# A change to a kernel

A Trainium2 kernel in raw Bass. Each change is traced through the code before it is run; then its result is given, and at the end why.

## The inputs

From the reference program:

~~~python
D_MODEL = 1024
BATCH = 1
SEQ = 256
DEPTH = 2
N_A_LAYERS = DEPTH // 2
N_B_LAYERS = DEPTH - N_A_LAYERS
LRU_WIDTH = D_MODEL
LRU_HEADS = 8
LRU_BLOCK = LRU_WIDTH // LRU_HEADS
CONV_WIDTH = 4
LRU_C = 8.0
ATTN_HEADS = 16
ATTN_HEAD_DIM = 64
ATTN_WIDTH = ATTN_HEADS * ATTN_HEAD_DIM
Q_BLOCK = 128
PEER_HEADS = 8
PEER_NKEYS = 128
PEER_EXPERTS = PEER_NKEYS * PEER_NKEYS
PEER_TOPK = 16
PEER_QDIM = 256
PEER_HALF = PEER_QDIM // 2
PEER_CHUNK = 128
PLE_DIM = 256
EPS = 1e-6
DEPTH_2 = 1
D_ATTN = D_MODEL // 2
HEAD_DIM_A = 64
N_HEADS_A = D_ATTN // HEAD_DIM_A
DILATED_PAIRS = ((128, 1), (512, 4), (2048, 16))
D_REC = D_MODEL - D_ATTN
HGRN_EXPAND = 128
N_HEADS_R = D_REC // HGRN_EXPAND
HEAD_DIM_R = D_REC // N_HEADS_R
HGRN_CHUNK = 32
D_FORGET = N_HEADS_R * HGRN_EXPAND
D_IN = 3 * D_ATTN + 2 * D_FORGET + 2 * D_REC
N_EXPERTS = 32
TOP_K = 4
D_FF = D_MODEL
SWIGLU_LIMIT = 7.0
SWIGLU_ALPHA = 1.702
MOE_BLOCK = 128
_drawn_inputs = setup_inputs
def setup_inputs(seed=0):
    out = dict(first_inputs(seed))
    for name, value in second_inputs(seed + 1).items():
        if name != "x":
            out[name + "_2"] = value
    return out
def setup_inputs(seed=0):
    import zlib
    import numpy as np
    out = dict(_drawn_inputs(seed))
    spreads = {}
    factors = {'a_b_r': 5.425,
     'a_b_i': 5.209,
     'norm_ffn': 2.799,
     'norm_ple': 4.641,
     'hgrn_lb_2': 3.028,
     'hgrn_norm_w_2': 2.674,
     'g_post_ffn_2': 3.97,
     'b_router_2': 2.669,
     'b_gu_2': 8.0,
     'b_down_2': 8.0}
    for name, (base, spread) in spreads.items():
        noise = np.random.default_rng([zlib.crc32(name.encode()), seed]).standard_normal(out[name].shape)
        drawn = base * np.exp(spread * noise) if base else spread * noise
        out[name] = __import__('jax').numpy.asarray(drawn.astype(out[name].dtype))
    for name, factor in factors.items():
        out[name] = (out[name] * factor).astype(out[name].dtype)
    return out
~~~

## The kernel

This version passes the check below. Parts that the changes do not touch are left out, as marked.

~~~python
from contextlib import ExitStack
import numpy as np
# ... lines 3 to 8 stand in the diff
ACT = mybir.ActivationFunctionType
AX = mybir.AxisListType
P = 128
T = 256
TT = T // P
D = 1024
KC = D // P
EPS = 1e-6
HEADS = 16
PH = 8
NK = 128
TOPK = 16
E2 = 32
# ... lines 22 to 28 stand in the diff
STREAM = (
    ("a_in", 4, "AA"), ("a_gates", 1, "A" * 8), ("a_out", 2, "DD"),
# ... lines 31 to 35 left out
    ("ada", 12, "DD"), ("mix_in", 7, ("AA", "AA", "AA", "DD", "AA", "AA", "DD")), ("mix_out", 2, "DD"),
    ("moe", 6, ("D", "D", "D", "DAAA", "A", "A")),
# ... lines 38 to 54 stand in the diff
        "ada0", "ada1", "ada2", "ada3", "ada4", "ada5")
# ... lines 56 to 58 left out
def constant_tables():
# ... lines 60 to 75 left out
    iota = np.tile(np.arange(32, dtype=np.float32), (P, 1))
    small = np.concatenate([np.eye(P, dtype=np.float32), np.tile(np.arange(P, dtype=np.float32), (P, 1))], 1)
    late = np.concatenate([mask, tri, one, neg, cnt, rec, reset, iota], 1)
# ... lines 79 to 85 stand in the diff
    with ExitStack() as ctx:
        def sb(name, shape, dt=F32):
            return ctx.enter_context(nc.sbuf_tensor(name, shape, dt))
        def sem(name):
# ... lines 90 to 97 stand in the diff
        vecs = sb("vecs", [P, len(VECS), 8])
        ss = sb("ss", [P, 2])
        ms = sb("ms", [P, 2])
# ... lines 101 to 114 stand in the diff
        cabf = sb("cabf", [P, 2, TOPK])
        tiny = sb("tiny", [P, 16, 8])
# ... lines 117 to 137 stand in the diff
        lru = [region(8448 + 2048 * i, KC, T) for i in range(6)]
        gate_sb = region(2048, TT, D)
# ... lines 140 to 201 left out
        sgm = region(14848, 2, 2, P)
# ... lines 203 to 209 stand in the diff
        x_loaded = sem("x_loaded")
        small_loaded = sem("small_loaded")
        var_ready, std_ready, hs_ready = sem("var_ready"), sem("std_ready"), sem("hs_ready")
        turned, xT_ready = sem("turned"), sem("xT_ready")
        pads_ready, conv_ready, spl_ready = sem("pads_ready"), sem("conv_ready"), sem("spl_ready")
        expl_ready = sem("expl_ready")
        tanh_ready, sqrt_ready, gated_ready = sem("tanh_ready"), sem("sqrt_ready"), sem("gated_ready")
# ... lines 217 to 223 stand in the diff
        o_done, o_taken = sem("o_done"), sem("o_taken")
        cond_sig, cond_ready, diag_ready, row_done, row_taken = (
            sem("cond_sig"), sem("cond_ready"), sem("diag_ready"), sem("row_done"), sem("row_taken"))
        silu_sig, silu_taken = sem("silu_sig"), sem("silu_taken")
        da_done, da_in, da_exp, da_p, da_turned, da_copied, da_o, da_taken = [sem(f"dil_{n}") for n in (
            "scores", "max", "exp", "probs", "turned", "copied", "out", "taken")]
        lb_in, lb_sig, f_ready, logf_ready, b_ready, eb_ready, kd_ready = [sem(f"rec_{n}") for n in (
            "lb_in", "lb_sig", "f", "logf", "b", "exp", "kd")]
        kdt_done, kdt_taken, am_done, am_taken, delta_done, state_ready, ro_done = [sem(f"rec_{n}") for n in (
            "kdt_done", "kdt_taken", "am_done", "am_taken", "delta_done", "state", "out")]
        moe_loaded, logits_done, gexp2_in, gexp2_out, g_ready, gT_done, gT_ready, bd_done, act_ready, sig_ready = [
            sem(f"moe_{n}") for n in ("loaded", "logits", "exp_in", "exp_out", "gates", "gates_turned", "gatesT",
                                      "bias_out", "act", "sigmoid")]
        blocks_ready, first_S, gather0_done, gather0_taken, S_ready, moe_done = [sem(f"moe_{n}") for n in (
            "blocks", "first_onehot", "gather0_done", "gather0_taken", "onehot", "done")]
        member_ready, ranks_done = sem("moe_member"), sem("moe_ranks")
        y_ready, out_stored = sem("y_ready"), sem("out_stored")
        block = ctx.enter_context(nc.Block())
# ... lines 242 to 269 stand in the diff
            load(FIRST["a_gates"], d["a_gates"], words=16 * P)
# ... lines 271 to 279 left out
            n0 = FIRST["moe"]
            w = d["moe"]
            for s in range(RING):
# ... lines 283 to 302 stand in the diff
                    pe.wait_ge(act_took if TILE_ENGINE[m - 3] == "A" else dve_took, TILE_NTH[m - 3])
            def features(stage, s, rhs, free=bank_free, extra=0, n=None):
                n = FIRST[stage] + s if n is None else n
                w = slot_in(n, extra).rearrange("p (k f) -> p k f", k=KC)
                m = ENDS[n] - 2
                for t in range(2):
                    free(m + t)
                    for f in range(2):
                        c = (2 * t + f) * P
                        for k in range(KC):
                            mm = pe.matmul(psum[:, (m + t) % 3, f * T:(f + 1) * T], w[:, k, c:c + P], rhs[:, k, :],
                                           start=(k == 0), stop=(k == KC - 1))
                    mm.then_inc(tile_done, 1)
            def tokens(stage, s, lhs, free=bank_free, extra=0, n=None):
# ... lines 317 to 319 left out
                for t in range(TT):
# ... lines 321 to 324 left out
                    mm.then_inc(tile_done, 1)
            def turn(i, src=hs):
                pe.wait_ge(hs_ready, 2 * (i + 1))
                for b in range(4):
                    for k in range(2):
                        for t in range(TT):
                            c = (2 * b + k) * P
# ... lines 332 to 337 stand in the diff
            for s in range(4):
                features("a_in", s, xT)
# ... lines 340 to 352 left out
            def peer(l, i):
                turn(i)
                pe.wait_ge(xT_ready, 4 * (i + 1) + 4 * l)
# ... lines 356 to 359 left out
                pe.wait_ge(act_took, TILE_NTH[m - 1])
                for g in range(8):
                    bank_free(m + g)
                    for f in range(4):
                        j = 4 * (g % 4) + f
# ... lines 365 to 412 stand in the diff
                for s in range(2):
                    tokens(f"ple_gate{l}", s, xT)
# ... lines 415 to 536 left out
            for c in range(7):
# ... lines 538 to 544 left out
                if c in (2, 6):
                    t = c // 4
                    pe.wait_ge(state_ready, 4 * (c + 1))
                    for a in range(REC_HEADS):
                        o = psum[:, 6 + t, a * P:(a + 1) * P]
                        pe.matmul(o, am[:, a, t, :], vr[:, t, a * P:(a + 1) * P], start=True, stop=False,
                                  skip_group_check=True)
# ... lines 552 to 606 left out
            n0, m0 = FIRST["moe"], tile0("moe")
            n = pe.value_load(blocks[0:1, 0:1], min_val=E2, max_val=2 * E2)
            with pe.Fori(0, n) as i:
                def free(m):
                    j = m - m0
                    if j < 3:
                        pe.wait_ge(act_took, i * 5 + (TILE_NTH[m + 6] - 5))
                    elif TILE_ENGINE[m - 3] == "A":
                        pe.wait_ge(act_took, i * 5 + TILE_NTH[m - 3])
# ... lines 616 to 627 stand in the diff
                        scatter(False)
# ... lines 629 to 632 left out
                mm.then_inc(tile_done, 1)
                free(m0 + 5)
                free(m0 + 6)
                for mm in gather(lambda b: (m0 + 5 + b) % 3):
# ... lines 637 to 647 stand in the diff
            spread(4)
        @block.scalar
        def _(act):
            act.dma_start(small[:], d["small"]).then_inc(small_loaded, 16)
            act.dma_start(vecs[:], d["vecs"]).then_inc(small_loaded, 16)
            def tile_in(m, plus=0):
                act.wait_ge(tile_done, plus + (m + 1))
                return psum[:, m % 3, :]
            def root(i):
                act.wait_ge(var_ready, i + 1)
# ... lines 658 to 663 stand in the diff
            m = tile0("a_in")
            for g in range(4):
                act.activation(gy[:, 2 * g:2 * g + 2, :], two(tile_in(m + g)), ACT.Gelu_apprx_tanh).then_inc(act_took, 1)
            act.wait_ge(pads_ready, 1)
            for g in range(4, 8):
                act.activation(xb[:, 2 * g - 8:2 * g - 6, 3:3 + T], two(tile_in(m + g)), ACT.Copy).then_inc(act_took, 1)
# ... lines 670 to 684 left out
            def peer(l, i):
                root(i)
                m = tile0(f"peer_q{l}")
                for g in range(8):
                    act.activation(qT[:, 2 * g:2 * g + 2, :], two(tile_in(m + g)), ACT.Copy).then_inc(act_took, 1)
                m = tile0(f"peer_keys{l}")
# ... lines 691 to 720 stand in the diff
                m = tile0(f"ple_gate{l}")
                for g in range(4):
                    act.activation(gate_sb[:, g % 2, (g // 2) * 512:(g // 2 + 1) * 512], tile_in(m + g),
                                   ACT.Sigmoid).then_inc(act_took, 1)
# ... lines 725 to 801 left out
            m = tile0("moe")
# ... lines 803 to 818 left out
        def _(dve):
            def tile_in(m, plus=0):
                dve.wait_ge(tile_done, plus + (m + 1))
                return psum[:, m % 3, :]
# ... lines 823 to 838 left out
            def gains(i, gain, gain2=None, shift=None):
                for b in range(4):
# ... lines 841 to 846 left out
                    if shift is None:
                        j.then_inc(xT_ready, 1)
                if gain2 is not None:
                    dve.drain().then_inc(xT_ready, 4)
                if shift is not None:
                    dve.drain()
# ... lines 853 to 858 stand in the diff
            dve.drain()
# ... lines 860 to 925 left out
            def peer(l, i):
# ... lines 927 to 984 stand in the diff
                    dve.tensor_reduce(sums[:, t, :], cval[:, t], AX.X, ALU.add)
# ... lines 986 to 992 left out
                dve.wait_ge(pick_turned, l + 1)
# ... lines 994 to 1007 stand in the diff
                    x = acts[:, :, bass.ds(at, 4)]
# ... lines 1009 to 1015 left out
                for g in range(60, 64):
# ... lines 1017 to 1022 stand in the diff
                        o = h[:, t, c * 512:(c + 1) * 512]
                        dve.tensor_tensor(o, o, psum[:, 4 + 2 * t + c, :], ALU.add)
                dve.drain()
            def ple(l, i):
# ... lines 1027 to 1030 left out
                dve.wait_ge(act_took, TILE_NTH[m - 1])
# ... lines 1032 to 1298 left out
            m = tile0("moe")
# ... lines 1300 to 1333 left out
        def _(pool):
# ... lines 1335 to 1346 left out
def kernel(**inputs):
# ... lines 1348 to 1361 left out
    out["peer_wq"] = np.stack([_columns(w) for w in a["peer_w_q"]])
# ... lines 1363 to 1369 stand in the diff
    out["ple_proj"] = np.ascontiguousarray(
# ... lines 1371 to 1374 left out
    out["bo"] = _columns(a["b_w_o"][0])
# ... lines 1376 to 1385 stand in the diff
    out["br"] = a["b_router_2"]
# ... lines 1387 to 1392 left out
~~~

## The check

Each version is built for the chip and then run in the instruction-level simulator with its race detector on. The run must end, and the outputs must be finite and agree with the reference within bounds. A version can fail by a data race, a semaphore race, a deadlock, NaN or inf, wrong values, a read of memory that it has not written, or a refusal by the build. The simulator fills memory that was never written with NaN and refuses most reads of bytes that still belong to an earlier tile. The race detector takes semaphore waits and drains, with what follows from them, as order. Queue order serves between TensorE's matmuls and transposes, except in the row-tile case below; on another engine it does not order a compute instruction's write after an earlier compute instruction's read, whatever the distance. It also counts as data races, when nothing orders them, two engines on one PSUM bank and 32-partition quadrant, reads included; two matmuls from different row tiles of one tiling mode into one bank and quadrant; and two Pool instructions in which different Q7 cores both read or both write the same 16 partitions, the cores being counted from each operand's start partition. A wait on an engine's compute instruction covers its earlier compute instructions. Most reads of SBUF or PSUM bytes last written under another tensor's name are refused, padding included.

## Change 1, to the kernel above

~~~diff
--- before.py
+++ after.py
@@ -3,6 +3,7 @@
 import concourse.bass as bass
 from concourse import mybir
 F32 = mybir.dt.float32
+F32R = mybir.dt.float32r
 U32 = mybir.dt.uint32
 I32 = mybir.dt.int32
 ALU = mybir.AluOpType
@@ -22,7 +23,10 @@
 DIL_HEADS = 8
 REC_HEADS = 4
 CHUNK = 32
-RING = 3
+RING = 2
+UNIT = 512
+UNITS = 8
+PARTS = 3
 SLOT = 4096
 NEG = -3.0e38
 SC = 0.125
@@ -38,17 +42,19 @@
 )
 BLOCK_TILES = 9
 def stream_plan():
-    first, ends, engine, nth = {}, [], [], []
+    first, ends, engine, nth, unit = {}, [], [], [], {}
     count = {"A": 0, "D": 0, "-": 0}
     for stage, slots, who in STREAM:
         first[stage] = len(ends)
+        if stage.startswith(("peer_u", "peer_v")):
+            unit[stage] = UNITS * 32 * len(unit)
         for s in range(slots):
             for e in (who[s] if isinstance(who, tuple) else who):
                 count[e] += 1
                 engine.append(e)
                 nth.append(count[e])
             ends.append(len(engine))
-    return first, ends, engine, nth
+    return first, ends, engine, nth, unit
 VECS = ("norm_mix0", "norm_mix1", "kv_norm", "norm_ffn0", "norm_ffn1", "norm_ple0", "norm_ple1", "final_norm",
         "conv0", "conv1", "conv2", "conv3", "conv_b", "b_r", "b_i", "lam",
         "g_pre_mix", "g_post_mix", "g_pre_ffn", "g_post_ffn", "mix_norm", "c", "lb",
@@ -79,7 +85,8 @@
     assert late.shape[1] == C_END
     return small, late
 def build(nc, d):
-    FIRST, ENDS, TILE_ENGINE, TILE_NTH = stream_plan()
+    FIRST, ENDS, TILE_ENGINE, TILE_NTH, FIRST_UNIT = stream_plan()
+    SPLIT = {FIRST[k] + s: FIRST_UNIT[k] + UNITS * s for k in FIRST_UNIT for s in range(32)}
     def tile0(stage):
         s = FIRST[stage]
         return ENDS[s - 1] if s else 0
@@ -90,8 +97,21 @@
             return ctx.enter_context(nc.semaphore(name))
         ring = sb("ring", [P, RING, SLOT])
         big = sb("big", [P, 32768])
+        def region(at, *shape):
+            n = int(np.prod(shape))
+            v = big[:, at:at + n]
+            if len(shape) == 2:
+                return v.rearrange("p (a b) -> p a b", a=shape[0])
+            if len(shape) == 3:
+                return v.rearrange("p (a b c) -> p a b c", a=shape[0], b=shape[1])
+            return v
         h = sb("h", [P, TT, D])
-        xT = sb("xT", [P, KC, T])
+        xT = region(20480, KC, T)
+        whi = sb("whi", [P, PARTS, UNIT], F32R)
+        wlo = sb("wlo", [P, PARTS, UNIT], F32R)
+        xhi = sb("xhi", [P, KC * T], F32R)
+        xlo = sb("xlo", [P, KC * T], F32R)
+        zero = sb("zero", [P, P])
         small = sb("small", [P, 2 * P])
         ident = small[:, 0:P]
         iota = small[:, P:2 * P]
@@ -101,14 +121,15 @@
         std = sb("std", [P, 2])
         rstd = sb("rstd", [P, 2])
         pick = sb("pick", [P, 3, TT, P])
-        pickT = sb("pickT", [P, 3, T])
+        scratch = sb("scratch", [P, 3 * T])
+        pickT = scratch[:].rearrange("p (a b) -> p a b", a=3)
         cval = sb("cval", [P, TT, PH, TOPK])
         sv = sb("sv", [P, 2, TOPK])
         si = sb("si", [P, 2, TOPK], U32)
         sif = sb("sif", [P, 2, TOPK])
-        keys_in = sb("keys_in", [P, 2, NK])
-        work = sb("work", [P, TOPK, TOPK])
-        cand = sb("cand", [P, TOPK, TOPK])
+        keys_in = scratch[:, 0:T].rearrange("p (a b) -> p a b", a=2)
+        work = scratch[:, T:2 * T].rearrange("p (a b) -> p a b", a=TOPK)
+        cand = scratch[:, 2 * T:3 * T].rearrange("p (a b) -> p a b", a=TOPK)
         cv = sb("cv", [P, TOPK])
         ci = sb("ci", [P, TOPK], U32)
         cab = sb("cab", [P, 2, TOPK], U32)
@@ -117,21 +138,15 @@
         psum = ctx.enter_context(nc.psum_tensor("psum", [P, 8, 512], F32))
         def V8(name):
             return vecs[:, V[name], :]
-        def region(at, *shape):
-            n = int(np.prod(shape))
-            v = big[:, at:at + n]
-            if len(shape) == 2:
-                return v.rearrange("p (a b) -> p a b", a=shape[0])
-            if len(shape) == 3:
-                return v.rearrange("p (a b c) -> p a b c", a=shape[0], b=shape[1])
-            return v
         hs = region(0, TT, D)
         acts = region(0, NK, T)
         scores = region(112 * T, TT, 16, NK)
         qT = region(96 * T, 16, T)
-        xflat = xT[:].rearrange("p a b -> p (a b)")
-        hot = xflat.rearrange("p (b r k n) -> p b r k n", b=2, r=2, k=4)
-        vstage = xflat.rearrange("p (b c) -> p b c", b=2)
+        xh3, xl3 = (v[:].rearrange("p (k t) -> p k t", k=KC) for v in (xhi, xlo))
+        hot1 = xhi[:, 0:1024].rearrange("p (b k n) -> p b k n", b=2, k=4)
+        hot2 = [v.rearrange("p (b k n) -> p b k n", b=2, k=4) for v in (xhi[:, 1024:2048], xlo[:, 0:1024])]
+        gate_hi = xlo[:, 1024:1024 + T]
+        vhi, vlo = (v[:].rearrange("p (b c) -> p b c", b=2) for v in (xhi, xlo))
         gy = region(2048, KC, T)
         xb = region(4096, KC, T + 3)
         xc = region(4096 + KC * (T + 3), KC, T)
@@ -203,7 +218,12 @@
         lin = region(15360, 2, 2, P)
         row2 = region(16384, D)
         acc = region(18432, TT, D)
-        loaded = [sem(f"slot_loaded{i}") for i in range(RING)]
+        loaded = [sem(f"half_loaded{i}") for i in range(2 * RING)]
+        half_done = sem("half_done")
+        hi_ready, lo_ready = sem("hi_ready"), sem("lo_ready")
+        part_room = sem("part_room")
+        xhi_ready, xlo_ready, vhi_ready, vlo_ready = sem("xhi_ready"), sem("xlo_ready"), sem("vhi_ready"), sem("vlo_ready")
+        hot1_ready = sem("hot1_ready")
         tile_done = sem("tile_done")
         act_took = sem("act_took")
         dve_took = sem("dve_took")
@@ -217,7 +237,7 @@
         topk_done, gexp_in, gexp_out = sem("topk_done"), sem("gexp_in"), sem("gexp_out")
         pick_ready, pick_turned, pickT_ready = sem("pick_ready"), sem("pick_turned"), sem("pickT_ready")
         hot_ready, wmat_done, gated_acts = sem("hot_ready"), sem("wmat_done"), sem("gated_acts")
-        vstage_ready, residual_ready = sem("vstage_ready"), sem("residual_ready")
+        zero_ready = sem("zero_ready")
         p_loaded, late_loaded = sem("p_loaded"), sem("late_loaded")
         z_done, zabs_ready, zlog_ready, lm_ready = sem("z_done"), sem("zabs_ready"), sem("zlog_ready"), sem("lm_ready")
         suffix_done, aexp_in, aexp_out, a_ready = sem("suffix_done"), sem("aexp_in"), sem("aexp_out"), sem("a_ready")
@@ -242,28 +262,35 @@
         @block.sync
         def _(sp):
             sp.dma_start(h[:], d["x"][0].rearrange("(a p) d -> p a d", p=P)).then_inc(x_loaded, 16)
-            def load(n, src, words=SLOT, free_at=None):
-                if n >= RING:
-                    sp.wait_ge(tile_done, ENDS[n - RING] if free_at is None else free_at)
-                sp.dma_start(ring[:, n % RING, 0:words], src).then_inc(loaded[n % RING], 16)
+            def half(n, f, src, words=SLOT):
+                at = f * words // 2
+                sp.dma_start(ring[:, n % RING, at:at + words // 2], src[:, at:at + words // 2]).then_inc(
+                    loaded[2 * (n % RING) + f], 16)
+            def load(n, src, words=SLOT):
+                b = n - RING
+                for f in range(2):
+                    if b in SPLIT:
+                        sp.wait_ge(lo_ready, SPLIT[b] + UNITS // 2 * (f + 1))
+                    elif b >= 0 and f == 0:
+                        sp.wait_ge(tile_done, ENDS[b])
+                    half(n, f, src, words)
             def plain(stage, w):
                 for s in range(w.shape[0]):
                     load(FIRST[stage] + s, w[s])
-            def long(stage, w, slots, body):
-                n0 = FIRST[stage]
+            def experts(stage, w):
+                n0, u0 = FIRST[stage], FIRST_UNIT[stage]
                 for s in range(RING):
                     load(n0 + s, w[s])
-                rolled = (slots - RING) // body * body
-                with sp.Fori(0, rolled // body) as i:
-                    for j in range(body):
-                        load(n0 + RING + j, w[i * body + (RING + j)], free_at=i * (2 * body) + ENDS[n0 + j])
-                for s in range(RING + rolled, slots):
-                    load(n0 + s, w[s])
+                with sp.Fori(0, 15) as i:
+                    for s in range(RING):
+                        for f in range(2):
+                            sp.wait_ge(lo_ready, i * (RING * UNITS) + (u0 + UNITS * s + UNITS // 2 * (f + 1)))
+                            half(n0 + s, f, w[i * RING + (s + RING)])
             def peer(l):
                 plain(f"peer_q{l}", d["peer_wq"][l])
                 load(FIRST[f"peer_keys{l}"], d["keys"][l], words=16 * NK)
-                long(f"peer_u{l}", d["peer_u"][l], 32, RING)
-                long(f"peer_v{l}", d["peer_v"][l], 32, RING)
+                experts(f"peer_u{l}", d["peer_u"][l])
+                experts(f"peer_v{l}", d["peer_v"][l])
                 plain(f"ple_gate{l}", d["ple_gate"][l])
                 load(FIRST[f"ple_proj{l}"], d["ple_proj"][l], words=2 * D)
             plain("a_in", d["a_in"])
@@ -283,20 +310,26 @@
                 load(n0 + s, w[0, s])
             sp.wait_ge(blocks_ready, 1)
             n = sp.value_load(blocks[0:1, 0:1], min_val=E2, max_val=2 * E2)
+            def turn_of(s, i, src):
+                sp.wait_ge(half_done, i * 6 + (s + 7))
+                half(n0 + s, 0, src)
+                sp.wait_ge(tile_done, i * BLOCK_TILES + ENDS[n0 + s])
+                half(n0 + s, 1, src)
             with sp.Fori(0, n - 1) as i:
-                for s in range(RING):
-                    load(n0 + RING + s, w[i % E2, RING + s], free_at=i * BLOCK_TILES + ENDS[n0 + s])
-                for s in range(RING):
-                    load(n0 + 2 * RING + s, w[(i + 1) % E2, s], free_at=i * BLOCK_TILES + ENDS[n0 + RING + s])
-            for s in range(RING):
-                load(n0 + RING + s, w[E2 - 1, RING + s], free_at=(n - 1) * BLOCK_TILES + ENDS[n0 + s])
+                for s in range(4):
+                    turn_of(s, i, w[i % E2, s + 2])
+                for s in range(4, 6):
+                    turn_of(s, i, w[(i + 1) % E2, s - 4])
+            for s in range(4):
+                turn_of(s, n - 1, w[E2 - 1, s + 2])
             sp.wait_ge(y_ready, TT)
             sp.dma_start(d["out"][0].rearrange("(a p) d -> p a d", p=P), hs).then_inc(out_stored, 16)
             sp.wait_ge(out_stored, 16)
         @block.tensor
         def _(pe):
-            def slot_in(n, extra=0):
-                pe.wait_ge(loaded[n % RING], extra + 16 * (n // RING + 1))
+            def slot_in(n, extra=0, halves=(0, 1)):
+                for f in halves:
+                    pe.wait_ge(loaded[2 * (n % RING) + f], extra + 16 * (n // RING + 1))
                 return ring[:, n % RING, :]
             def bank_free(m):
                 if m >= 3 and TILE_ENGINE[m - 3] != "-":
@@ -332,6 +365,11 @@
                             mm = pe.transpose(psum[:, 4 + b, k * T + t * P:k * T + (t + 1) * P],
                                               src[:, t, c:c + P], ident)
                     mm.then_inc(turned, 1)
+            def unit(j, plus=0):
+                pe.wait_ge(lo_ready, plus + (j + 1))
+                return whi[:, j % PARTS, :], wlo[:, j % PARTS, :]
+            pe.sem_inc(part_room, 2)
+            pe.sem_inc(half_done, 6)
             pe.wait_ge(small_loaded, 32)
             turn(0)
             pe.wait_ge(xT_ready, 4)
@@ -365,48 +403,70 @@
                         mm = pe.matmul(psum[:, (m + g) % 3, f * P:(f + 1) * P], qT[:, j, (g // 4) * P:(g // 4 + 1) * P],
                                        w[:, j * NK:(j + 1) * NK], start=True, stop=True)
                     mm.then_inc(tile_done, 1)
-                n0, m0 = FIRST[f"peer_u{l}"], tile0(f"peer_u{l}")
-                with pe.Fori(0, 10) as it:
-                    def free(m):
-                        pe.wait_ge(act_took, it * 6 + TILE_NTH[m - 3])
-                    for s in range(RING):
-                        features(None, s, xT, free=free, extra=it * 16, n=n0 + s)
-                for s in range(30, 32):
-                    features(f"peer_u{l}", s, xT)
+                m0, u0 = tile0(f"peer_u{l}"), FIRST_UNIT[f"peer_u{l}"]
+                pe.wait_ge(xlo_ready, l + 1)
+                def u_slots(slots, it=0):
+                    for s in range(slots):
+                        for t in range(2):
+                            m = m0 + 2 * s + t
+                            pe.wait_ge(act_took, it * 12 + TILE_NTH[m - 3])
+                            for f in range(2):
+                                o = psum[:, m % 3, f * T:(f + 1) * T]
+                                for c in range(2):
+                                    j = u0 + UNITS * s + 4 * t + 2 * f + c
+                                    hi, lo = unit(j, it * 48)
+                                    for k in range(4):
+                                        w = slice(k * P, (k + 1) * P)
+                                        mm = pe.matmul(o, hi[:, w], xh3[:, 4 * c + k, :], start=(c + k == 0), stop=False)
+                                        if k == 0:
+                                            mm.then_inc(part_room, 1)
+                                        pe.matmul(o, hi[:, w], xl3[:, 4 * c + k, :], start=False, stop=False)
+                                        mm = pe.matmul(o, lo[:, w], xh3[:, 4 * c + k, :], start=False,
+                                                       stop=(c == 1 and k == 3))
+                            mm.then_inc(tile_done, 1)
+                with pe.Fori(0, 5) as it:
+                    u_slots(6, it)
+                m0, u0 = m0 + 60, u0 + 240
+                u_slots(2)
                 pe.wait_ge(pick_ready, l + 1)
                 for r in range(3):
                     for t in range(TT):
                         c = (r % 2) * T + t * P
                         mm = pe.transpose(psum[:, 4 + r // 2, c:c + P], pick[:, r, t, :], ident)
                 mm.then_inc(pick_turned, 1)
-                pe.wait_ge(pickT_ready, l + 1)
                 with pe.Fori(0, 16) as it:
                     for g in range(4):
                         pe.wait_ge(hot_ready, it * 4 + (64 * l + g + 1))
                         for k in range(4):
-                            mm = pe.matmul(psum[:, 4 + g, k * P:(k + 1) * P], hot[:, g % 2, 0, k, :],
-                                           hot[:, g % 2, 1, k, :], start=True, stop=True)
+                            o = psum[:, 4 + g, k * P:(k + 1) * P]
+                            pe.matmul(o, hot1[:, g % 2, k, :], hot2[0][:, g % 2, k, :], start=True, stop=False)
+                            mm = pe.matmul(o, hot1[:, g % 2, k, :], hot2[1][:, g % 2, k, :], start=False, stop=True)
                         mm.then_inc(wmat_done, 1)
-                n0 = FIRST[f"peer_v{l}"]
-                def v_slot(s, n, at, extra=0, first=False, last=False):
-                    pe.wait_ge(vstage_ready, at)
-                    w = slot_in(n, extra)
-                    for e in range(4):
-                        for t in range(TT):
-                            for c in range(2):
-                                mm = pe.matmul(psum[:, 4 + 2 * t + c, :],
-                                               vstage[:, s % 2, e * T + t * P:e * T + (t + 1) * P],
-                                               w[:, e * D + c * 512:e * D + (c + 1) * 512],
-                                               start=first and e == 0, stop=last and e == 3, skip_group_check=True)
-                        if e % 2:
-                            mm.then_inc(tile_done, 1)
-                for s in range(2):
-                    v_slot(s, n0 + s, 32 * l + s + 1, first=(s == 0))
-                with pe.Fori(0, 4) as it:
-                    for s in range(2, 8):
-                        v_slot(s, n0 + s, it * 6 + (32 * l + s + 1), extra=it * 32)
-                for s in range(26, 32):
-                    v_slot(s, n0 + s, 32 * l + s + 1, last=(s == 31))
+                u0 = FIRST_UNIT[f"peer_v{l}"]
+                pe.wait_ge(vlo_ready, 32 * l + 1)
+                pe.wait_ge(zero_ready, 1)
+                for b in range(4):
+                    pe.matmul(psum[:, 4 + b, :], zero[:], h[:, 0, 0:512], start=True, stop=False, skip_group_check=True)
+                def v_slots(slots, s0, it=0, last=False):
+                    for s in range(slots):
+                        pe.wait_ge(vlo_ready, it * 6 + (32 * l + s0 + s + 1))
+                        for q in range(UNITS):
+                            e, c = q // 2, q % 2
+                            hi, lo = unit(u0 + UNITS * (s0 + s) + q, it * 48)
+                            for t in range(TT):
+                                x = slice(e * T + t * P, e * T + (t + 1) * P)
+                                o = psum[:, 4 + 2 * t + c, :]
+                                end = last and s == slots - 1 and e == 3
+                                mm = pe.matmul(o, vhi[:, s % 2, x], hi, start=False, stop=False, skip_group_check=True)
+                                if t == 0:
+                                    mm.then_inc(part_room, 1)
+                                pe.matmul(o, vlo[:, s % 2, x], hi, start=False, stop=False, skip_group_check=True)
+                                mm = pe.matmul(o, vhi[:, s % 2, x], lo, start=False, stop=end, skip_group_check=True)
+                            if q % 4 == 3:
+                                mm.then_inc(tile_done, 1)
+                with pe.Fori(0, 5) as it:
+                    v_slots(6, 0, it)
+                v_slots(2, 30, last=True)
             def ple(l, i):
                 turn(i)
                 pe.wait_ge(xT_ready, 4 * (i + 1) + 4 * l)
@@ -616,12 +676,15 @@
                     else:
                         pe.wait_ge(dve_took, i * 4 + TILE_NTH[m - 3])
                 for s in range(4):
-                    w = slot_in(n0 + s, i * 32).rearrange("p (k f) -> p k f", k=KC)
                     free(m0 + s)
                     for f in range(4):
+                        if f % 2 == 0:
+                            w = slot_in(n0 + s, i * 48, (f // 2,)).rearrange("p (g k f) -> p g k f", g=4, k=KC)
                         for k in range(KC):
-                            mm = pe.matmul(psum[:, (m0 + s) % 3, f * P:(f + 1) * P], w[:, k, f * P:(f + 1) * P],
+                            mm = pe.matmul(psum[:, (m0 + s) % 3, f * P:(f + 1) * P], w[:, f, k, :],
                                            xgT[:, k, :], start=(k == 0), stop=(k == KC - 1))
+                        if f == 1:
+                            mm.then_inc(half_done, 1)
                     mm.then_inc(tile_done, 1)
                     if s == 0:
                         pe.wait_ge(act_took, i * 5 + (TILE_NTH[m0 + 8] - 5))
@@ -637,11 +700,14 @@
                     mm.then_inc(tile_done, 1)
                 pe.wait_ge(act_ready, i * 4 + 4)
                 for s in range(4, 6):
-                    w = slot_in(n0 + s, i * 32).rearrange("p (k f) -> p k f", k=KC)
                     m = m0 + 3 + s
                     free(m)
                     for k in range(KC):
+                        if k % 4 == 0:
+                            w = slot_in(n0 + s, i * 48, (k // 4,)).rearrange("p (k f) -> p k f", k=KC)
                         mm = pe.matmul(psum[:, m % 3, :], actT[:, k, :], w[:, k, :], start=(k == 0), stop=(k == KC - 1))
+                        if k == 3:
+                            mm.then_inc(half_done, 1)
                     mm.then_inc(tile_done, 1)
             pe.wait_ge(act_took, n * 5 + (TILE_NTH[m0 + 8] - 5))
             scatter(True).then_inc(moe_done, 1)
@@ -658,6 +724,13 @@
                 act.activation(std[:], ms[:], ACT.Sqrt).then_inc(std_ready, 1)
             def two(x):
                 return x.rearrange("p (a b) -> p a b", a=2)
+            def high(j, n, f, it=None):
+                plus, extra = (0, 0) if it is None else (it * 48, it * 48)
+                if f % 4 == 0:
+                    act.wait_ge(loaded[2 * (n % RING) + f // 4], extra + 16 * (n // RING + 1))
+                act.wait_ge(part_room, plus + (j + 1))
+                act.activation(whi[:, j % PARTS, :], ring[:, n % RING, f * UNIT:(f + 1) * UNIT],
+                               ACT.Copy).then_inc(hi_ready, 1)
             act.wait_ge(spl_ready, 1)
             act.activation(tiny[:, 1, :], tiny[:, 0, :], ACT.Exp, scale=-1.0).then_inc(expl_ready, 1)
             root(0)
@@ -691,30 +764,49 @@
                 for g in range(8):
                     act.activation(scores[:, g // 4, 4 * (g % 4):4 * (g % 4) + 4, :],
                                    tile_in(m + g).rearrange("p (a b) -> p a b", a=4), ACT.Copy).then_inc(act_took, 1)
-                m = tile0(f"peer_u{l}")
+                act.wait_ge(xT_ready, 4 * (i + 1) + 4 * l)
+                act.activation(xhi[:], xT.rearrange("p a b -> p (a b)"), ACT.Copy).then_inc(xhi_ready, 1)
+                m, n0, u0 = tile0(f"peer_u{l}"), FIRST[f"peer_u{l}"], FIRST_UNIT[f"peer_u{l}"]
                 flat = acts.rearrange("p a b -> p (a b)")
-                with act.Fori(0, 9) as it:
-                    for g in range(6):
-                        act.activation(flat[:, bass.ds(it * (6 * 512) + g * 512, 512)], tile_in(m + g, it * 6),
-                                       ACT.Gelu_apprx_tanh).then_inc(act_took, 1)
-                for g in range(54, 64):
-                    if g == 56:
-                        act.wait_ge(topk_done, l + 1)
-                    act.activation(flat[:, g * 512:(g + 1) * 512], tile_in(m + g),
-                                   ACT.Gelu_apprx_tanh).then_inc(act_took, 1)
+                for j in range(PARTS):
+                    high(u0 + j, n0, j)
+                def u_slots(slots, s0, it=None):
+                    for s in range(s0, s0 + slots):
+                        for q in range(UNITS):
+                            j = UNITS * s + q + PARTS
+                            high(u0 + j, n0 + j // UNITS, j % UNITS, it)
+                            if q % 4 == 3:
+                                g = 2 * s + q // 4
+                                at = g * 512 if it is None else it * (12 * 512) + g * 512
+                                x = tile_in(m + g, 0 if it is None else it * 12)
+                                act.activation(flat[:, bass.ds(at, 512)], x, ACT.Gelu_apprx_tanh).then_inc(act_took, 1)
+                with act.Fori(0, 4) as it:
+                    u_slots(6, 0, it)
+                act.wait_ge(topk_done, l + 1)
+                u_slots(8, 24)
                 act.wait_ge(gexp_in, l + 1)
                 act.activation(cval[:], cval[:], ACT.Exp).then_inc(gexp_out, 1)
+                act.wait_ge(pickT_ready, 2 * l + 1)
+                act.activation(gate_hi, scratch[:, 2 * T:3 * T], ACT.Copy).then_inc(pickT_ready, 1)
                 act.wait_ge(gated_acts, 64 * (l + 1))
-                mv = tile0(f"peer_v{l}")
-                for s in range(2):
-                    act.activation(vstage[:, s, :], flat[:, s * D:(s + 1) * D], ACT.Copy).then_inc(vstage_ready, 1)
+                n0, u0 = FIRST[f"peer_v{l}"], FIRST_UNIT[f"peer_v{l}"]
+                def stage(b, at):
+                    act.activation(vhi[:, b, :], flat[:, bass.ds(at, D)], ACT.Copy).then_inc(vhi_ready, 1)
+                def v_slots(slots, s0, it=None):
+                    for s in range(s0, s0 + slots):
+                        for q in range(UNITS):
+                            j = UNITS * s + q + PARTS
+                            if j < 256:
+                                high(u0 + j, n0 + j // UNITS, j % UNITS, it)
+                            if q == 1 and s < 31:
+                                stage((s + 1) % 2, (s + 1) * D if it is None else it * (6 * D) + (s + 1) * D)
+                stage(0, 0)
                 with act.Fori(0, 5) as it:
-                    for s in range(2, 8):
-                        act.wait_ge(tile_done, it * 12 + (mv + 2 * (s - 2) + 2))
-                        act.activation(vstage[:, s % 2, :], flat[:, bass.ds(it * (6 * D) + s * D, D)],
-                                       ACT.Copy).then_inc(vstage_ready, 1)
+                    v_slots(6, 0, it)
+                v_slots(2, 30)
             def ple(l, i):
-                act.wait_ge(vstage_ready, 32 * (l + 1))
+                act.wait_ge(vhi_ready, 32 * (l + 1))
+                act.wait_ge(vlo_ready, 32 * (l + 1))
                 act.dma_start(pT, d["pT"][l]).then_inc(p_loaded, 16)
                 act.dma_start(late, d["late"]).then_inc(late_loaded, 16)
                 root(i)
@@ -853,6 +945,11 @@
                     for b in range(4):
                         o = xT[:, 2 * b:2 * b + 2, :]
                         dve.tensor_tensor(o, o, wide(shift[:, 2 * b:2 * b + 2], T), ALU.add).then_inc(xT_ready, 1)
+            def low(j, n, f, it=None):
+                dve.wait_ge(hi_ready, (0 if it is None else it * 48) + (j + 1))
+                dve.tensor_tensor(wlo[:, j % PARTS, :], ring[:, n % RING, f * UNIT:(f + 1) * UNIT],
+                                  whi[:, j % PARTS, :].bitcast(F32), ALU.subtract).then_inc(lo_ready, 1)
+            dve.memset(zero[:], 0.0).then_inc(zero_ready, 1)
             dve.wait_ge(small_loaded, 32)
             nl, t0, e1, s1, s2, pl = (tiny[:, i, :] for i in (2, 0, 1, 3, 4, 5))
             dve.tensor_scalar(nl, V8("lam"), -1.0, None, ALU.mult)
@@ -927,58 +1024,90 @@
                 scales(i, h)
                 scaled()
                 gains(i, V8(f"norm_ffn{l}"))
+                dve.wait_ge(xhi_ready, l + 1)
+                dve.tensor_tensor(xlo[:], xT.rearrange("p a b -> p (a b)"), xhi[:].bitcast(F32),
+                                  ALU.subtract).then_inc(xlo_ready, 1)
                 dve.wait_ge(act_took, TILE_NTH[tile0(f"peer_keys{l}") + 7])
                 sflat = scores.rearrange("p a b c -> p (a b c)")
                 cvflat = cval[:].rearrange("p a b c -> p (a b c)")
                 pflat = [pick[:, r].rearrange("p a b -> p (a b)") for r in range(3)]
                 iota16 = iota[:, 0:TOPK]
-                wflat, cflat = work[:].rearrange("p a b -> p (a b)"), cand[:].rearrange("p a b -> p (a b)")
-                def best16(vals, idx, src, scratch):
+                wflat, cflat = work.rearrange("p a b -> p (a b)"), cand.rearrange("p a b -> p (a b)")
+                def best16(vals, idx, src, spare):
                     dve.max(vals[:, 0:8], src)
                     dve.drain()
+                    yield 1
                     dve.max_index(idx[:, 0:8], vals[:, 0:8], src)
-                    dve.match_replace(out=scratch, in_to_replace=vals[:, 0:8], in_values=src, imm_value=NEG)
-                    dve.drain()
-                    dve.max(vals[:, 8:16], scratch)
-                    dve.drain()
-                    dve.max_index(idx[:, 8:16], vals[:, 8:16], scratch)
-                with dve.Fori(0, TT * PH) as it:
-                    dve.tensor_copy(keys_in[:].rearrange("p a b -> p (a b)"), sflat[:, bass.ds(it * 256, 256)])
-                    dve.drain()
+                    dve.match_replace(out=spare, in_to_replace=vals[:, 0:8], in_values=src, imm_value=NEG)
+                    dve.drain()
+                    yield 1
+                    dve.max(vals[:, 8:16], spare)
+                    dve.drain()
+                    dve.max_index(idx[:, 8:16], vals[:, 8:16], spare)
+                def topk(at):
+                    dve.tensor_copy(keys_in.rearrange("p a b -> p (a b)"), sflat[:, bass.ds(at(256), 256)])
+                    dve.drain()
+                    yield 1
                     for half in range(2):
-                        best16(sv[:, half, :], si[:, half, :], keys_in[:, half, :], wflat[:, half * P:(half + 1) * P])
-                    dve.drain()
+                        yield from best16(sv[:, half, :], si[:, half, :], keys_in[:, half, :], wflat[:, half * P:(half + 1) * P])
+                    dve.drain()
+                    yield 1
                     dve.tensor_copy(sif[:], si[:])
-                    dve.tensor_tensor(cand[:], sv[:, 0, :].unsqueeze(2).to_broadcast([P, TOPK, TOPK]),
+                    dve.tensor_tensor(cand, sv[:, 0, :].unsqueeze(2).to_broadcast([P, TOPK, TOPK]),
                                       sv[:, 1, :].unsqueeze(1).to_broadcast([P, TOPK, TOPK]), ALU.add)
                     dve.drain()
-                    best16(cv, ci, cflat, wflat)
-                    dve.drain()
-                    dve.tensor_copy(cvflat[:, bass.ds(it * TOPK, TOPK)], cv[:])
+                    yield 1
+                    yield from best16(cv, ci, cflat, wflat)
+                    dve.drain()
+                    yield 1
+                    dve.tensor_copy(cvflat[:, bass.ds(at(TOPK), TOPK)], cv[:])
                     dve.tensor_single_scalar(cab[:, 0, :], ci[:], 4, ALU.logical_shift_right)
                     dve.tensor_single_scalar(cab[:, 1, :], ci[:], 15, ALU.bitwise_and)
                     dve.drain()
+                    yield 1
                     dve.tensor_copy(cabf[:], cab[:])
                     dve.drain()
+                    yield 1
                     for half in range(2):
                         w = work if half else cand
-                        dve.tensor_tensor(w[:], iota16.unsqueeze(1).to_broadcast([P, TOPK, TOPK]),
+                        dve.tensor_tensor(w, iota16.unsqueeze(1).to_broadcast([P, TOPK, TOPK]),
                                           cabf[:, half, :].unsqueeze(2).to_broadcast([P, TOPK, TOPK]), ALU.is_equal)
                     dve.drain()
+                    yield 1
                     for half in range(2):
                         w = work if half else cand
-                        dve.tensor_tensor(w[:], w[:], sif[:, half, :].unsqueeze(1).to_broadcast([P, TOPK, TOPK]),
+                        dve.tensor_tensor(w, w, sif[:, half, :].unsqueeze(1).to_broadcast([P, TOPK, TOPK]),
                                           ALU.mult)
                     dve.drain()
+                    yield 1
                     for half in range(2):
                         w = work if half else cand
-                        dve.tensor_reduce(pflat[half][:, bass.ds(it * TOPK, TOPK)], w[:], AX.X, ALU.add)
-                    dve.drain()
-                for t in range(TT):
-                    dve.tensor_tensor(pick[:, 2, t].rearrange("p (a b) -> p a b", a=PH), cval[:, t],
-                                      cval[:, t, :, 0:1].to_broadcast([P, PH, TOPK]), ALU.subtract)
+                        dve.tensor_reduce(pflat[half][:, bass.ds(at(TOPK), TOPK)], w, AX.X, ALU.add)
+                    dve.drain()
+                    yield 1
+                def topk_end():
+                    for t in range(TT):
+                        dve.tensor_tensor(pick[:, 2, t].rearrange("p (a b) -> p a b", a=PH), cval[:, t],
+                                          cval[:, t, :, 0:1].to_broadcast([P, PH, TOPK]), ALU.subtract)
+                    dve.drain()
+                    dve.tensor_copy(cval[:].rearrange("p a b c -> p (a b c)"), pflat[2]).then_inc(gexp_in, 1)
+                n0, u0 = FIRST[f"peer_u{l}"], FIRST_UNIT[f"peer_u{l}"]
+                for j in range(PARTS):
+                    low(u0 + j, n0, j)
+                with dve.Fori(0, 4) as it:
+                    for r in range(4):
+                        steps = topk(lambda n: it * (4 * n) + r * n)
+                        for q in range(12):
+                            j = 12 * r + q + PARTS
+                            low(u0 + j, n0 + j // UNITS, j % UNITS, it)
+                            for _ in range(2 if q < 11 else 99):
+                                if next(steps, 0) == 0:
+                                    break
                 dve.drain().then_inc(topk_done, 1)
-                dve.tensor_copy(cval[:].rearrange("p a b c -> p (a b c)"), pflat[2]).then_inc(gexp_in, 1)
+                for j in range(192 + PARTS, 256 + PARTS):
+                    if j == 192 + 8:
+                        topk_end()
+                    low(u0 + j, n0 + j // UNITS, j % UNITS)
                 dve.wait_ge(gexp_out, l + 1)
                 sums = tiny[:, 7:9, :]
                 for t in range(TT):
@@ -994,14 +1123,18 @@
                 dve.tensor_copy(pickT[:, 0:2, :], two(psum[:, 4, :]))
                 dve.tensor_copy(pickT[:, 2, :], psum[:, 5, 0:T])
                 dve.drain().then_inc(pickT_ready, 1)
+                dve.wait_ge(pickT_ready, 2 * l + 2)
+                dve.tensor_tensor(pickT[:, 2, :], pickT[:, 2, :], gate_hi.bitcast(F32), ALU.subtract)
+                dve.drain().then_inc(hot1_ready, 1)
                 dve.wait_ge(act_took, TILE_NTH[tile0(f"peer_v{l}") - 1])
                 dve.wait_ge(tile_done, tile0(f"peer_v{l}"))
-                kflat = pickT[:].rearrange("p a b -> p (a b)")
+                kflat = scratch
                 def one_hot(g, at):
                     for k in range(4):
-                        dve.tensor_scalar(hot[:, g % 2, 0, k, :], iota, kflat[:, bass.ds(at + k, 1)], None, ALU.is_equal)
-                        i = dve.tensor_scalar(hot[:, g % 2, 1, k, :], iota, kflat[:, bass.ds(at + (T + k), 1)],
-                                              kflat[:, bass.ds(at + (2 * T + k), 1)], ALU.is_equal, ALU.mult)
+                        dve.tensor_scalar(hot1[:, g % 2, k, :], iota, kflat[:, bass.ds(at + k, 1)], None, ALU.is_equal)
+                        for part, gates in ((0, gate_hi.bitcast(F32)), (1, kflat[:, 2 * T:3 * T])):
+                            i = dve.tensor_scalar(hot2[part][:, g % 2, k, :], iota, kflat[:, bass.ds(at + (T + k), 1)],
+                                                  gates[:, bass.ds(at + k, 1)], ALU.is_equal, ALU.mult)
                     i.then_inc(hot_ready, 1)
                 def gate(g, at, n):
                     dve.wait_ge(wmat_done, n)
@@ -1017,6 +1150,27 @@
                     if g < 63:
                         one_hot(g + 1, 4 * (g + 1))
                     gate(g, 4 * g, 64 * l + g + 1)
+                n0, u0 = FIRST[f"peer_v{l}"], FIRST_UNIT[f"peer_v{l}"]
+                aflat = acts.rearrange("p a b -> p (a b)")
+                def stage(s, at, plus=0):
+                    dve.wait_ge(vhi_ready, plus + (32 * l + s + 1))
+                    dve.tensor_tensor(vlo[:, s % 2, :], aflat[:, bass.ds(at, D)], vhi[:, s % 2, :].bitcast(F32),
+                                      ALU.subtract).then_inc(vlo_ready, 1)
+                def v_slots(slots, s0, it=None):
+                    for s in range(s0, s0 + slots):
+                        for q in range(UNITS):
+                            j = UNITS * s + q + PARTS
+                            if j < 256:
+                                low(u0 + j, n0 + j // UNITS, j % UNITS, it)
+                            if q == 3 and s < 31:
+                                if it is None:
+                                    stage(s + 1, (s + 1) * D)
+                                else:
+                                    stage(s + 1, it * (6 * D) + (s + 1) * D, it * 6)
+                stage(0, 0)
+                with dve.Fori(0, 5) as it:
+                    v_slots(6, 0, it)
+                v_slots(2, 30)
                 dve.wait_ge(tile_done, ENDS[FIRST[f"peer_v{l}"] + 31])
                 for t in range(TT):
                     for c in range(2):
@@ -1363,7 +1517,7 @@
     out["keys"] = np.ascontiguousarray(
         a["peer_sub_keys"].reshape(2, 16, NK, P).transpose(0, 3, 1, 2)).reshape(2, P, 16 * NK)
     out["peer_u"] = np.ascontiguousarray(
-        a["peer_u"].reshape(2, P, 32, 4, KC, P).transpose(0, 2, 5, 4, 3, 1)).reshape(2, 32, P, SLOT)
+        a["peer_u"].reshape(2, P, 32, 4, KC, P).transpose(0, 2, 5, 3, 4, 1)).reshape(2, 32, P, SLOT)
     out["peer_v"] = np.ascontiguousarray(
         a["peer_v"].reshape(2, P, 32, SLOT).transpose(0, 2, 1, 3))
     out["ple_gate"] = np.stack([_columns(w) for w in a["ple_w_gate"]])
@@ -1376,10 +1530,10 @@
     out["ada"] = _columns(a["w_ada_2"][0])
     out["mix_in"] = _columns(a["w_in_2"][0])
     out["mix_out"] = _columns(a["w_out_2"][0])
-    moe = np.empty((E2, 6, P, KC, 512), np.float32)
-    moe[:, 0:4] = a["w_gu_2"][0].reshape(E2, KC, P, 2, 4, 256).transpose(0, 4, 2, 1, 3, 5).reshape(E2, 4, P, KC, 512)
-    moe[:, 4:6] = a["w_down_2"][0].reshape(E2, KC, P, 2, 512).transpose(0, 3, 2, 1, 4)
-    out["moe"] = moe.reshape(E2, 6, P, SLOT)
+    moe = np.empty((E2, 6, P, SLOT), np.float32)
+    moe[:, 0:4] = a["w_gu_2"][0].reshape(E2, KC, P, 2, 4, 2, P).transpose(0, 4, 2, 3, 5, 1, 6).reshape(E2, 4, P, SLOT)
+    moe[:, 4:6] = a["w_down_2"][0].reshape(E2, KC, P, 2, 512).transpose(0, 3, 2, 1, 4).reshape(E2, 2, P, SLOT)
+    out["moe"] = moe
     out["bgu"] = np.ascontiguousarray(a["b_gu_2"][0].reshape(E2, 16, P).transpose(2, 0, 1))
     out["bdn"] = a["b_down_2"][0]
     out["wr"] = np.ascontiguousarray(a["w_router_2"][0].reshape(KC, P, E2).transpose(1, 0, 2))
~~~

### Trace

1. Hunks in order.
- F32R is added; RING goes 3 to 2; UNIT, UNITS=8 and PARTS=3 are new. `stream_plan` numbers units: 256 per peer_u/peer_v stage.
- SBUF: `xT` moves into `big` at 20480; whi, wlo, xhi, xlo and zero are new; keys_in, work, cand and pickT share `scratch`. The hot and vstage views become views of xhi/xlo.
- Semaphores: four half loads, half_done, hi_ready, lo_ready, part_room, x/v hi and lo, hot1_ready, zero_ready. vstage_ready goes.
- SP loads half slots; the expert loops wait on lo_ready; the MoE loop uses half_done.
- PE: three-term split matmuls for u and v, two-term for hot, zero matmuls open banks 4-7, MoE reads by halves.
- ACT: `high`, xhi, gate_hi, vhi. DVE: `low`, xlo, top-k as a generator, gate remainder, vlo.
- Host: peer_u and moe layouts.

2. Space. Large tensors: ring 32768, big 131072, h 8192, whi+wlo 12288, xhi+xlo 16384, sum 200704 bytes. Add zero 512, small 1024, vecs 29*32=928, four [P,2] tensors 32, pick 3072, scratch 3072, cval 1024, sv/si/sif 384, cv/ci 128, cab/cabf 256, tiny 512: 211648. The Trainium skill gives about 208 KiB usable, 212992 bytes. The printed tensors fit with about 1,200 bytes over; allocations in the omitted lines cannot be counted.

3. Does `xT` in `big` get overwritten too early? It spans 20480..22527. acc ends at 20480, qT starts at 24576. Gelu group g writes acts from 512g, reaching 20480 at g=40. By then PE has passed `pe.wait_ge(xlo_ready, l + 1)`, so both xT reads are done, and the u matmuls use xh3/xl3. lru[5] spans 18688..20735 and shares 256 words with xT; its writers are in lines left out.

4. Ring halves. Expert trip i, slot s, half f waits lo_ready at 16i + u0 + 8s + 4(f+1): the four units of that half from slot 2i+s. The low instruction waits for hi_ready, so both readers are covered. Six slots put three loads into each ring slot, matching `it * 48` in `high`. The count agrees.

5. MoE halves. half_done starts at 6 and gains 6 per trip; `i * 6 + (s + 7)` asks for s+1 halves of trip i. The second half waits for ENDS, m0+1, 2, 3, 7, 8, 9. Slot 3's late wait (m0+7) holds back only slot 5's second half, which PE needs after its gather tiles. The host transpose (0,4,2,3,5,1,6) gives [2,2,KC,P], so g=2a+b and w[:, f, k, :] selects the former column group. No hang here.

6. Reuse of the whi/wlo parts, first trips. PE does `pe.sem_inc(part_room, 2)` and one increment per unit, at that unit's first matmul. `high(j)` waits part_room >= j+1.
- j=0 needs 1, j=1 needs 2: both free at the start.
- j=2 needs 3: PE's first matmul of unit 0, which needs lo_ready 1. DVE issues low(0) after hi_ready 1. It proceeds.
- j=3 needs 4: unit 1's first matmul is complete, so PE has finished unit 0 in part 0. DVE's low(0) preceded unit 0. The reuse is ordered.
So high(j) requires PE to have entered unit j-2. A middle trip (j=100) needs 101, so unit 98 is begun, and nothing but lo_ready and act_took holds PE there.

7. Top-k interleave. `topk` yields 1 + 4 + 1 + 1 + 2 + 6 = 15 times; 11 positions of q take up to 22 steps, so it completes. 4*4 = 16 passes cover TT*PH. Scores start at 28672, while the rolled gelus stop at 24576; topk_done precedes the rest. This closes.

8. Does the last u trip stay inside what PE can release? ACT runs `u_slots(8, 24)`, with `j = UNITS * s + q + PARTS` and an unconditional `high(u0 + j, ...)`. At s=31, q=5, 6, 7, j is 256, 257, 258: the first three units of peer_v. Only the v loop has `if j < 256`.
For l=0, u0=0:
- high(256) needs part_room 257: 2 plus 255 units. Met.
- high(257) needs 258: 2 plus all 256 u units. Met.
- high(258) needs 259. PE has given 2 + 256 = 258. The next increment is the `t == 0` matmul of v unit 0.

9. Can PE reach v unit 0 while ACT stands at high(258)? After u, PE runs `pe.wait_ge(pick_ready, l + 1)`, then the hot loop on hot_ready, then `pe.wait_ge(vlo_ready, 32 * l + 1)`.
- vlo_ready comes from DVE's stage(0, 0), which waits vhi_ready 1. ACT increments that in its own stage(0, 0), queued after gexp_in, after the gate_hi copy and after `gated_acts`, all behind high(258). ACT's queue is strict FIFO by the Trainium skill (TensorE page), so it cannot pass.
- DVE is held as well: its loop runs `range(192 + PARTS, 256 + PARTS)`, so low(258) waits hi_ready 259, which ACT has not given. That loop comes before `dve.wait_ge(gexp_out, l + 1)` and the gate work, so pick_ready is not reached.
The cycle is ACT on part_room 259, PE on pick_ready 1, DVE on hi_ready 259.

10. Is there another source for part_room? The printed lines hold one sem_inc of 2, the u inc at `k == 0`, which runs once per unit (the `hi, lo = unit(...)` loop, 32*8 = 256 times), and the v inc. u_slots covers 5*48 + 16 = 256 units exactly. The short count stands, and it does not depend on timing.

11. Remaining places, briefly.
- v staging: stage(s+1) follows high(8s+4), which shows PE past unit 8s+2, so vhi of slot s-1 is free.
- gate_hi overwrites xlo[1024:1280] after ACT's last u tile wait; PE has finished with xl3.
- pickT_ready alternates DVE, ACT with values 1, 2; each wait has one possible meeting increment.
- Zero matmuls follow vlo_ready, after DVE's last gate reads of banks 4-7.
- Operands pair F32R with F32R, and both factors of the zero matmuls are F32; the Trainium skill does not say more about F32R rounding.

12. Weighing. Data order looks sound where printed, and the space sum is tight but fits the visible lines. The shortage of one part_room increment at the u/v border is met on the first layer on every schedule, before any output. The forecast is that the run stops with ACT, PE and DVE waiting on each other.

Verdict before the run: it deadlocks (chance of passing: 4 in 100).

### Result

The version deadlocked.

~~~text
DeadlockException: Deadlock detected!
simulate(): machine quiescent with 26 timeline(s) still parked — deadlock:
  core 0 I-12638: parked on SemWait { wait: SyncWait { sync_type: semaphore, id: 120, ant_name: Some("hs_ready"), wait_mode: sem_ge_imm, wait_value: Some(18), wait_reg: None }, receive_overhead_ns: 8 }
  core 0 I-12665: parked on SemWait { wait: SyncWait { sync_type: semaphore, id: 106, ant_name: Some("lo_ready"), wait_mode: sem_ge_reg, wait_value: None, wait_reg: Some("SP_tmp_155") }, receive_overhead_ns: 0 }
  core 0 I-2034: parked on SemWait { wait: SyncWait { sync_type: semaphore, id: 133, ant_name: Some("pick_ready"), wait_mode: sem_ge_imm, wait_value: Some(1), wait_reg: None }, receive_overhead_ns: 29 }
  core 0 I-6928: parked on SemWait { wait: SyncWait { sync_type: semaphore, id: 107, ant_name: Some("part_room"), wait_mode: sem_ge_imm, wait_value: Some(259), wait_reg: None }, receive_overhead_ns: 8 }
[cut]
~~~

## Trying a fix

Steps 8 and 9 found it: among the printed waits are ACT's part_room 259, PE's pick_ready 1 and likely SP's lo_ready; DVE's line is cut. ACT and DVE can defer v unit 2 until stage(0, 0); an extra initial count would free parts early.

~~~diff
--- before.py
+++ after.py
@@ -775,5 +775,6 @@
                         for q in range(UNITS):
                             j = UNITS * s + q + PARTS
-                            high(u0 + j, n0 + j // UNITS, j % UNITS, it)
+                            if j < 256 + PARTS - 1:
+                                high(u0 + j, n0 + j // UNITS, j % UNITS, it)
                             if q % 4 == 3:
                                 g = 2 * s + q // 4
@@ -802,4 +803,5 @@
                                 stage((s + 1) % 2, (s + 1) * D if it is None else it * (6 * D) + (s + 1) * D)
                 stage(0, 0)
+                high(u0 + PARTS - 1, n0, PARTS - 1)
                 with act.Fori(0, 5) as it:
                     v_slots(6, 0, it)
@@ -1105,5 +1107,5 @@
                                     break
                 dve.drain().then_inc(topk_done, 1)
-                for j in range(192 + PARTS, 256 + PARTS):
+                for j in range(192 + PARTS, 256 + PARTS - 1):
                     if j == 192 + 8:
                         topk_end()
@@ -1169,4 +1171,5 @@
                                     stage(s + 1, it * (6 * D) + (s + 1) * D, it * 6)
                 stage(0, 0)
+                low(u0 + PARTS - 1, n0, PARTS - 1)
                 with dve.Fori(0, 5) as it:
                     v_slots(6, 0, it)
~~~

ACT and DVE now leave u after unit 257, whose count of 258 PE has given. Both stages then run, PE enters v unit 0 and gives 259, and unit 258 follows. Unit numbers stay consecutive in hi_ready and lo_ready, and each part is still reused only after its last reader. No memory is added. The risk is a fault the early stop hid: xT inside big beside left-out regions, or F32R rounding. A pass is somewhat more likely than not. Chance of passing: 66 in 100.

The patched version passed the check.

The run confirms the deferral: the check now passes, so the ring of waits is gone, and the check found no second fault behind it (not run on a chip). It cures the fault, since unit 258 waits until `stage(0, 0)` lets PE into v. Before PE enters v, two of its units are prepared instead of the three that change 1's loops asked for; the count of room never granted the third there. The four hunks were tested only together, and no printed line needs the same repair.

## Why change 1 failed

A part may be prepared ahead only if the consumer can grant its room without work queued behind the preparing wait. The rule comes from in-order queues and a wait for at least a count. Before the change no wait for weight room stood on ACT or DVE at the u/v border: PE read weights straight from `ring`, and SP loaded ahead on its own queue. The counts come from the code, so by step 9's queue rule a chip would hang too (not run).

The trace in hindsight. The forecast was right, by the real cause. Steps 8 and 9 decided it, and step 10's recount, 5*48 + 16 = 256, holds. Step 5's "Slot 3's late wait (m0+7) holds back only slot 5's second half" holds in effect: later loads stand behind that wait on SP, but the next one, in `turn_of` for s=4, needs a half_done increment that PE gives only after those tiles. Step 11's "PE past unit 8s+2" says too much: as in step 6, high(8s+4) shows only that PE has entered that unit, which is still enough to free vhi of slot s-1. Neither has a part in the failure. Step 2's space sum and step 3's lru writers rested on left-out lines; the build did reach the simulator, which settles the space doubt, and the patched version's pass shows no race or wrong value from xT in `big`.

To carry over. When a look-ahead producer loop runs past the end of one stage into the next, count the room credits at the border, and check that the consumer can issue the missing one without work queued behind the producer's wait.
